# A change to a kernel

A Trainium2 kernel in Tile. Each change is traced through the code before it is run; then its result is given, and at the end why.

## The inputs

From the reference program:

~~~python
D_MODEL = 1024
BATCH = 1
SEQ = 2048
DEPTH = 1
DEC_BATCH = 8
DEC_SEQ = 4
PAST_LEN = 16384
PAGE_SIZE = 128
D_MIX = D_MODEL
GLA_HEADS = 4
GLA_DV = (D_MIX // 2) // GLA_HEADS
GLA_DK = GLA_DV // 2
GLA_KW = GLA_HEADS * GLA_DK
GLA_VW = GLA_HEADS * GLA_DV
GLA_GATE_RANK = 16
GLA_GATE_TAU = 16.0
SSD_INNER = D_MIX - GLA_VW
SSD_HEAD_DIM = 64
SSD_HEADS = SSD_INNER // SSD_HEAD_DIM
SSD_GROUPS = 2
SSD_STATE = 128
SSD_CONV = 4
SSD_CONV_CH = SSD_INNER + 2 * SSD_GROUPS * SSD_STATE
CHUNK = 64
MEM_LEN = 256
XA_HEADS = 4
XA_HEAD_DIM = D_MODEL // XA_HEADS
D_FF = -(-8 * D_MODEL // (3 * 256)) * 256
IN_SIZES = (GLA_KW, GLA_KW, GLA_VW, GLA_VW, GLA_GATE_RANK, SSD_INNER, SSD_CONV_CH, SSD_HEADS)
IN_COLS = sum(IN_SIZES)
EPS = 1e-6
kernel_name = 'hymba_gla_ssd_xmem_step'
~~~

The reference program's inputs, by name, type and shape:

~~~text
x_prompt: float32 [1, 2048, 1024]
x_sample: float32 [8, 4, 1024]
mem_prompt: float32 [1, 256, 1024]
state_gla: float32 [1, 8, 4, 64, 128]
state_ssm: float32 [1, 8, 8, 64, 128]
state_conv: float32 [1, 8, 3, 1024]
cache_mem_k: float32 [1, 8, 256, 4, 256]
cache_mem_v: float32 [1, 8, 256, 4, 256]
ln_mix_pre: float32 [1, 1024]
ln_mix_post: float32 [1, 1024]
w_in: float32 [1, 1024, 3096]
gla_gate_w2: float32 [1, 16, 256]
gla_gate_b: float32 [1, 256]
gla_norm_w: float32 [1, 128]
ssd_conv_w: float32 [1, 4, 1024]
ssd_conv_b: float32 [1, 1024]
ssd_dt_bias: float32 [1, 8]
ssd_A_log: float32 [1, 8]
ssd_D: float32 [1, 8]
ssd_norm_w: float32 [1, 512]
w_out: float32 [1, 1024, 1024]
ln_xa_pre: float32 [1, 1024]
ln_xa_post: float32 [1, 1024]
mem_norm_w: float32 [1, 1024]
w_xq: float32 [1, 1024, 1024]
w_xk: float32 [1, 1024, 1024]
w_xv: float32 [1, 1024, 1024]
w_xo: float32 [1, 1024, 1024]
ln_ffn_pre: float32 [1, 1024]
ln_ffn_post: float32 [1, 1024]
w_gate: float32 [1, 1024, 2816]
w_up: float32 [1, 1024, 2816]
w_down: float32 [1, 2816, 1024]
~~~

## The kernel

This version passes the check below. Parts that the changes do not touch are left out, as marked.

~~~python
from contextlib import ExitStack
import numpy as np
import concourse.bass as bass
import concourse.tile as tile
from concourse import mybir
from concourse._compat import with_exitstack
from concourse.masks import make_identity
F32 = mybir.dt.float32
F32R = mybir.dt.float32r
I32 = mybir.dt.int32
AF = mybir.ActivationFunctionType
ALU = mybir.AluOpType
PSUM = bass.MemoryType.PSUM
P = 128
D = 1024
KT = D // P
BT = 512
CH = 128
NS = 32
NR = 8
FF = 2816
FT = FF // P
EPS = 1e-6
MEM = 256
def f(ap):
    return ap.bitcast(F32)
@with_exitstack
def hymba_kernel(ctx: ExitStack, tc: tile.TileContext, a: dict, o: dict, dbg: dict | None = None):
# ... lines 29 to 31 left out
    NB = seq // BT
    NCH = BT // CH
    const = ctx.enter_context(tc.tile_pool(name="const", bufs=1))
    sctx = ctx.enter_context(ExitStack())
    samp = sctx.enter_context(tc.tile_pool(name="samp", bufs=1, side="right"))
    wp = ctx.enter_context(tc.tile_pool(name="wp", bufs=2))
    small = ctx.enter_context(tc.tile_pool(name="small", bufs=4))
    acc = ctx.enter_context(tc.tile_pool(name="acc", bufs=4, space=PSUM))
    mx = ctx.enter_context(tc.tile_pool(name="mx", bufs=4, space=PSUM))
    def mxt():
        return mx.tile([P, 512], F32, name="mx")
    def acct():
        return acc.tile([P, 512], F32, name="acc")
    mixT = tc.dram_tile([P, 8, seq], F32, name="mixT")
    def cload(name, shape, src, eng=None):
        t = const.tile(shape, F32, name=name)
        (eng or nc.scalar).dma_start(out=t, in_=src)
        return t
    ident = const.tile([P, P], F32, name="ident")
    make_identity(nc, ident)
    ones = const.tile([P, P], F32, name="ones")
    nc.vector.memset(ones, 1.0)
    onesr = const.tile([P, P], F32R, name="onesr")
    nc.vector.memset(f(onesr), 1.0)
    epst = const.tile([P, 1], F32, name="epst")
    nc.vector.memset(epst, EPS)
    nhalf = const.tile([P, 8], F32, name="nhalf")
# ... lines 59 to 63 left out
    def wload(src):
        raw = wp.tile([P, 1024], F32, name="wraw", bufs=3)
        nc.sync.dma_start(out=raw, in_=src)
        hi = wp.tile([P, 1024], F32R, name="whi")
        nc.scalar.activation(hi, raw, AF.Copy)
        lo = wp.tile([P, 1024], F32R, name="wlo")
        nc.vector.tensor_tensor(lo, raw, f(hi), op=ALU.subtract)
        return raw, hi, lo
    def three(ps, wh, wl, ah, al, start, stop):
        nc.tensor.matmul(ps, lhsT=wh, rhs=ah, start=start, stop=False)
        nc.tensor.matmul(ps, lhsT=wh, rhs=al, start=False, stop=False)
        nc.tensor.matmul(ps, lhsT=wl, rhs=ah, start=False, stop=stop)
    def rstd_of(ss, n, width, rows=P, cols=1):
        ms = small.tile([P, 8], F32, name="ms")
        nc.vector.tensor_scalar(ms[:rows, :cols], ss, 1.0 / width, EPS, op0=ALU.mult, op1=ALU.add)
        rs = small.tile([P, 8], F32, name=n)
        nc.gpsimd.tensor_tensor(out=rs[:rows, :cols], in0=ms[:rows, :cols], in1=nhalf[:rows, :cols], op=ALU.pow)
        return rs
    s_xbc = samp.tile([P, 8, NR, 7], F32, name="s_xbc")
    s_z = samp.tile([P, 4, NS], F32, name="s_z")
    s_g = samp.tile([P, 4, NS], F32, name="s_g")
    s_q = samp.tile([P, 2, NS], F32, name="s_q")
    s_k = samp.tile([P, 2, NS], F32, name="s_k")
    s_sp = samp.tile([40, NS], F32, name="s_sp")
    s_v = samp.tile([NS, 512], F32, name="s_v")
    nc.scalar.dma_start(out=s_xbc[:, :, :, 0:3], in_=a["state_conv"])
    gate_b = cload("gate_b", [P, 2], a["gla_gate_b"])
    w2 = cload("w2", [16, 256], a["gla_gate_w2"])
    glaw = cload("glaw", [P, 1], a["gla_norm_w"])
# ... lines 93 to 97 left out
    ssdw = cload("ssdw", [P, 4], a["ssd_norm_w"])
    ahead = const.tile([P, 8], F32, name="ahead")
    nc.scalar.activation(ahead, alog, AF.Exp)
    nc.vector.tensor_scalar(ahead, ahead, -1.0, None, op0=ALU.mult)
    triu = const.tile([P, P], F32, name="triu")
    nc.gpsimd.affine_select(out=triu, in_=ones, pattern=[[1, P]], compare_op=ALU.is_ge, fill=0.0, base=0, channel_multiplier=-1)
    maski = const.tile([P, P], I32, name="maski")
    nc.vector.tensor_copy(maski, triu)
    def fold(dst, ps):
        nc.vector.tensor_copy(dst, ps[0:32])
        for g in range(1, 4):
            nc.vector.tensor_tensor(dst, ps[32 * g:32 * g + 32], dst, op=ALU.add)
    def softplus(out, ps, pl, rows, n):
        w = 8 * n
        x = pl.tile([P, 32], F32, name="spx")[:rows, :w]
        nc.vector.tensor_tensor(x.rearrange("p (c h) -> p c h", h=8), ps.rearrange("p (c h) -> p c h", h=8),
                                dtb[:rows].unsqueeze(1).broadcast_to([rows, n, 8]), op=ALU.add)
        e = pl.tile([P, 32], F32, name="spe")[:rows, :w]
        nc.scalar.activation(e, x, AF.Abs)
        nc.scalar.activation(e, e, AF.Exp, scale=-1.0)
        s = pl.tile([P, 32], F32, name="sps")[:rows, :w]
# ... lines 119 to 122 left out
        p = pl.tile([P, 32], F32, name="spp")[:rows, :w]
        nc.vector.tensor_scalar(p, e, 2.0 / 17, 2.0 / 15, op0=ALU.mult, op1=ALU.add)
        for n_ in (13, 11, 9, 7, 5, 3, 1):
            nc.vector.tensor_tensor(p, p, e, op=ALU.mult)
            nc.vector.tensor_scalar(p, p, 2.0 / n_, None, op0=ALU.add)
        nc.vector.tensor_tensor(p, p, s, op=ALU.mult)
        nc.vector.scalar_tensor_tensor(out, x, 0.0, p, op0=ALU.max, op1=ALU.add)
    def logsig(out, ps, bias, pl, w):
        t = pl.tile([P, w], F32, name="lsg", bufs=1)
        nc.scalar.activation(t, ps, AF.Abs, bias=bias)
        nc.scalar.activation(t, t, AF.Exp, scale=-1.0)
        nc.scalar.activation(t, t, AF.Ln, bias=1.0)
        nc.vector.tensor_scalar(out, ps, bias, 0.0, op0=ALU.add, op1=ALU.min)
        nc.vector.tensor_tensor(out, out, t, op=ALU.subtract)
    wqk = tc.dram_tile([2, 4, P, 2, 512], F32, name="wqk")
    wvo = tc.dram_tile([2, 4, P, 2, 512], F32, name="wvo")
    with ExitStack() as mctx:
        pm = mctx.enter_context(tc.tile_pool(name="pm", bufs=1, side="right"))
        def mt_(shape, name, dt=F32, bufs=1):
            return pm.tile(shape, dt, name=name, bufs=bufs)
        ss = small.tile([P, 8], F32, name="ss")
# ... lines 144 to 148 left out
        ps = mxt()
# ... lines 150 to 163 left out
        Kh, Kl, Vh, Vl = (mt_([P, KT, MEM], n, F32R) for n in ("Kh", "Kl", "Vh", "Vl"))
        def features(unit, out, u, hi, lo):
            _, wh, wl = wload(unit)
            ps = acct()
            for kt in range(KT):
                k0 = kt * P
                three(ps[:, 0:MEM], wh[:, k0:k0 + P], wl[:, k0:k0 + P], mh[:, kt], ml[:, kt], kt == 0, kt == KT - 1)
            raw = mt_([P, MEM], "kraw", bufs=2)
            nc.scalar.copy(raw, ps[:, 0:MEM])
            nc.scalar.activation(hi[:, u], raw, AF.Copy)
            nc.vector.tensor_tensor(lo[:, u], raw, f(hi)[:, u], op=ALU.subtract)
            nc.gpsimd.dma_start(out=out[u * P:(u + 1) * P], in_=raw)
# ... lines 176 to 188 left out
        def fold_vo(n, h):
            pss = [acct() for _ in range(2)]
            _, wh, wl = wload(a["w_xo"][n, h])
            for mt in range(2):
                for d in range(2):
                    ms = slice(mt * P, (mt + 1) * P)
                    three(pss[mt], Vh[:, 2 * h + d, ms], Vl[:, 2 * h + d, ms], wh[:, d * 512:(d + 1) * 512], wl[:, d * 512:(d + 1) * 512], d == 0, d == 1)
            t = mt_([P, 2, 512], "fold2", bufs=2)
            for mt in range(2):
                nc.scalar.copy(t[:, mt], pss[mt])
            nc.gpsimd.dma_start(out=wvo[n, h], in_=t)
# ... lines 200 to 210 left out
    pa1 = lctx.enter_context(tc.tile_pool(name="pa1", bufs=1, reuse_waits="tile"))
    lpool = {}
    def left_pool(name):
        lpool[name] = lctx.enter_context(tc.tile_pool(name=name, bufs=1, reuse_waits="tile"))
    with ExitStack() as actx:
        def pool(name, bufs=1, **kw):
            return actx.enter_context(tc.tile_pool(name=name, bufs=bufs, side="right", **kw))
        pa = pool("pa", reuse_waits="tile")
        pstate = pool("pstate", reuse_waits="tile")
        carry = pstate.tile([P, 8, 3], F32, name="carry")
        nc.vector.memset(carry, 0.0)
        Sg = pstate.tile([P, 2, P], F32, name="Sg")
        nc.vector.memset(Sg, 0.0)
        Ss = pstate.tile([P, 512], F32, name="Ss")
        nc.vector.memset(Ss, 0.0)
        attms = []
        for i in range(2):
            am = pstate.tile([P, 4, P], F32, name=f"attm{i}")
            nc.vector.memset(am, 0.0)
            attms.append(am)
        bmask = pstate.tile([16, 8], F32, name="bmask")
        nc.vector.tensor_tensor(bmask, ident[:16, 0:8], ident[:16, 8:16], op=ALU.add)
        rmask = pstate.tile([P, BT], F32, name="rmask")
        nc.vector.memset(rmask, 1.0)
        for c in range(NCH):
            nc.vector.memset(rmask[:, c * CH:c * CH + 1], 0.0)
        rbs, xst = {}, {}
        def tokens(b):
            has_s = b == 0
            T = BT + (NS if has_s else 0)
            ss = small.tile([P, 8], F32, name="ss")
            for i in range(4):
                xt = pa1.tile([P, D], F32, name="xt", bufs=1)
                nc.scalar.dma_start(out=xt, in_=a["x"][b * BT + i * P:b * BT + (i + 1) * P, :])
                nc.scalar.activation(xt, xt, AF.Square, accum_out=ss[:, i:i + 1])
            rs = rstd_of(ss[:, 0:4], "rs", D, cols=4)
            rb = pa1.tile([P, T], F32, name="rb", bufs=1)
            ps = mxt()
            for i in range(4):
                dg = pa1.tile([P, P], F32, name="dg", bufs=2)
                nc.vector.tensor_scalar(dg, ident, rs[:, i:i + 1], None, op0=ALU.mult)
                nc.tensor.matmul(ps[:, i * P:(i + 1) * P], lhsT=ones, rhs=dg, start=True, stop=True)
            nc.scalar.copy(rb[:, 0:BT], ps)
            if has_s:
                xt = pa1.tile([P, D], F32, name="xt", bufs=1)
                nc.scalar.dma_start(out=xt[:NS], in_=a["xs"])
                sss = small.tile([P, 8], F32, name="ss")
                nc.scalar.activation(xt[:NS], xt[:NS], AF.Square, accum_out=sss[:NS, 0:1])
                rss = rstd_of(sss[:NS, 0:1], "rs", D, rows=NS)
                dg = pa1.tile([P, P], F32, name="dg", bufs=2)
                nc.vector.tensor_scalar(dg[:NS, :NS], ident[:NS, :NS], rss[:NS, 0:1], None, op0=ALU.mult)
                ps = mxt()
                nc.tensor.matmul(ps[:, :NS], lhsT=ones[:NS], rhs=dg[:NS, :NS], start=True, stop=True)
                nc.scalar.copy(rb[:, BT:T], ps[:, :NS])
            rbs[b] = rb
        def activations(b):
            has_s = b == 0
            T = BT + (NS if has_s else 0)
            rb = rbs.pop(b)
            xh, xl = [], []
            sx = None
            if has_s:
                sx = pa1.tile([P, 8, NS], F32, name="sx")
            for kt in range(KT):
                xr = pa1.tile([P, T], F32, name="xr", bufs=2)
                nc.scalar.dma_start(out=xr[:, 0:BT], in_=a["xT"][kt * P:(kt + 1) * P, b * BT:(b + 1) * BT])
                if has_s:
                    nc.scalar.dma_start(out=xr[:, BT:T], in_=a["xsT"][kt * P:(kt + 1) * P, :])
                nc.vector.scalar_tensor_tensor(xr, xr, gmix[:, kt:kt + 1], rb, op0=ALU.mult, op1=ALU.mult)
                h = pa1.tile([P, T], F32R, name=f"xh{kt}")
                nc.scalar.activation(h, xr, AF.Copy)
                l = pa1.tile([P, T], F32R, name=f"xl{kt}")
                nc.vector.tensor_tensor(l, xr, f(h), op=ALU.subtract)
                if has_s:
                    nc.gpsimd.tensor_copy(sx[:, kt], xr[:, BT:T])
                xh.append(h)
                xl.append(l)
            xst[b] = xh, xl, sx
        def block(b, ahead_of=None):
            has_s = b == 0
            T = BT + (NS if has_s else 0)
            segs = [(0, 272), (272, 544)] if has_s else [(0, 512)]
            xh, xl, sx = xst.pop(b)
            def fm(u):
                _, wh, wl = wload(a["w_in_fm"][u])
                pss = [acc.tile([P, 512], F32, name="acc") for _ in segs]
                for kt in range(KT):
                    k0 = kt * P
                    for si, (n0, n1) in enumerate(segs):
                        three(pss[si][:, :n1 - n0], wh[:, k0:k0 + P], wl[:, k0:k0 + P], xh[kt][:, n0:n1], xl[kt][:, n0:n1],
                              kt == 0, kt == KT - 1)
                if has_s:
                    return [(pss[0][:, 0:272], 0, 272, False), (pss[1][:, 0:240], 272, 512, False), (pss[1][:, 240:272], 0, 32, True)]
                return [(pss[0], 0, 512, False)]
            xc = []
            for i in range(8):
                pre = pa.tile([P, 3 + BT], F32, name="pre", bufs=2)
                nc.gpsimd.tensor_copy(pre[:, 0:3], carry[:, i])
                for pp, lo, hi, of_s in fm(i):
                    if of_s:
                        nc.scalar.copy(s_xbc[:, i, :, 3:7], pp.rearrange("p (r t) -> p r t", t=4))
                    else:
                        nc.scalar.copy(pre[:, 3 + lo:3 + hi], pp)
                nc.gpsimd.tensor_copy(carry[:, i], pre[:, BT:BT + 3])
                cv = pa.tile([P, BT], F32, name="cv", bufs=2)
                nc.vector.tensor_scalar(cv, pre[:, 0:BT], convw[:, i, 0:1], convb[:, i:i + 1], op0=ALU.mult, op1=ALU.add)
                for j in range(1, 4):
                    nc.vector.scalar_tensor_tensor(cv, pre[:, j:j + BT], convw[:, i, j:j + 1], cv, op0=ALU.mult, op1=ALU.add)
                t = pa.tile([P, BT], F32, name=f"xc{i}")
                nc.scalar.activation(t, cv, AF.Silu)
                xc.append(t)
            sp = pa.tile([40, BT], F32, name="sp")
            for pp, lo, hi, of_s in fm(20):
                dst = s_sp if of_s else sp
                nc.scalar.copy(dst[:, lo:hi], pp[0:40])
            ps = mxt()
            for c in range(NCH):
                nc.tensor.transpose(ps[:, c * 8:(c + 1) * 8], sp[32:40, c * CH:(c + 1) * CH], ident[32:40, 32:40])
            dt = pa.tile([P, 32], F32, name="dt")
            softplus(dt, ps[:, 0:32], pa, P, 4)
            dA = pa.tile([P, 32], F32, name="dA")
# ... lines 332 to 336 left out
            lcl = pa.tile([P, 64], F32, name="lcl")
            nc.vector.tensor_copy(lcl, ps[:, 0:64])
            lc, ll = lcl[:, 0:32], lcl[:, 32:64]
            wl_ = pa.tile([P, 64], F32, name="wl_")
# ... lines 341 to 344 left out
            hl = pa.tile([P, NCH, 16], F32R, name="hl")
# ... lines 346 to 351 left out
            lcT = pa.tile([16, BT], F32, name="lcT")
            nc.vector.tensor_copy(lcT, ps[0:16])
            em = pa.tile([P, 2, NCH], F32, name="em")
            el = pa.tile([P, 2, NCH], F32, name="el")
            ebl = pa.tile([P, 2, NCH], F32, name="ebl")
            dd = []
            for j in range(2):
                ps = mxt()
                nc.tensor.matmul(ps, lhsT=w2[:, j * P:(j + 1) * P], rhs=sp[0:16], start=True, stop=True)
                bj = pa.tile([P, BT], F32, name=f"bd{j}")
                logsig(bj, ps, gate_b[:, j:j + 1], pa, BT)
                nc.vector.tensor_tensor_scan(bj, rmask, bj, 0.0, op0=ALU.mult, op1=ALU.add)
                b3 = bj.rearrange("p (c t) -> p c t", t=CH)
                nc.scalar.activation(em[:, j], b3[:, :, 63], AF.Exp, scale=1.0 / 16)
                nc.scalar.activation(ebl[:, j], b3[:, :, CH - 1], AF.Exp, scale=1.0 / 16)
                nc.vector.tensor_tensor(el[:, j], b3[:, :, CH - 1], b3[:, :, 63], op=ALU.subtract)
                nc.scalar.activation(el[:, j], el[:, j], AF.Exp, scale=1.0 / 16)
                dj = pa.tile([P, BT], F32, name=f"bd{2 + j}")
                nc.vector.tensor_tensor(dj.rearrange("p (c t) -> p c t", t=CH), b3, b3[:, :, 63:64].broadcast_to([P, NCH, CH]), op=ALU.subtract)
                nc.scalar.activation(bj, dj, AF.Exp, scale=1.0 / 16)
                nc.scalar.activation(dj, dj, AF.Exp, scale=-1.0 / 16)
                dd.append((bj, dj))
# ... lines 374 to 377 left out
            zt = [pa.tile([P, BT], F32, name=f"z{i}") for i in range(4)]
            for i in range(4):
                for pp, lo, hi, of_s in fm(8 + i):
                    nc.scalar.activation((s_z[:, i] if of_s else zt[i])[:, lo:hi], pp, AF.Silu)
            for c in range(NCH):
                cs = slice(c * CH, (c + 1) * CH)
                R = pa.tile([16, 8, CH], F32R, name="R")
                nc.gpsimd.tensor_tensor(out=R, in0=lcT[:, cs].unsqueeze(1).broadcast_to([16, 8, CH]),
                                        in1=bmask.unsqueeze(2).broadcast_to([16, 8, CH]), op=ALU.mult)
                E = pa.tile([P, 8, CH], F32, name="E", bufs=1)
                M = pa.tile([P, 8, CH], F32, name="M", bufs=1)
# ... lines 389 to 400 left out
                cbm = pa.tile([P, 2, CH], F32, name="cbm")
# ... lines 402 to 410 left out
                xdt = pa.tile([P, 512], F32, name="xdt", bufs=1)
                v3 = lambda t: t.rearrange("p (h d) -> p h d", d=64)
                nc.vector.tensor_tensor(v3(xdt), v3(px), dt[:, c * 8:(c + 1) * 8].unsqueeze(2).broadcast_to([P, 8, 64]), op=ALU.mult)
                xw = pa.tile([P, 512], F32, name="xw", bufs=1)
# ... lines 415 to 418 left out
                Bt = pa.tile([P, 256], F32, name="Bt", bufs=1)
# ... lines 420 to 426 left out
                for j in range(4):
                    yt = pa.tile([P, CH], F32, name="yt", bufs=2)
# ... lines 429 to 431 left out
                for g in range(2):
                    nc.tensor.matmul(pS[:, g * 256:(g + 1) * 256], lhsT=Bt[:, g * P:(g + 1) * P], rhs=xw[:, g * 256:(g + 1) * 256], start=True, stop=True)
                nc.vector.tensor_tensor(v3(Ss), v3(Ss), ell[:, c * 8:(c + 1) * 8].unsqueeze(2).broadcast_to([P, 8, 64]), op=ALU.mult)
                nc.vector.tensor_tensor(Ss, Ss, pS, op=ALU.add)
            gt = pa.tile([P, 4, BT], F32, name="gt")
            for i in range(4):
                for pp, lo, hi, of_s in fm(12 + i):
                    nc.scalar.activation((s_g if of_s else gt)[:, i, lo:hi], pp, AF.Silu)
            q = pa.tile([P, 2, BT], F32, name="q")
            k = pa.tile([P, 2, BT], F32, name="k")
            for j in range(2):
                for pp, lo, hi, of_s in fm(16 + j):
                    if of_s:
                        nc.scalar.copy(s_q[:, j], pp)
# ... lines 446 to 453 left out
            v = [pa.tile([P, 512], F32, name=f"v{i}") for i in range(4)]
            pv = [acc.tile([P, 512], F32, name="acc") for i in range(4)]
# ... lines 456 to 473 left out
            if b + 1 < NB:
                activations(b + 1)
            else:
                lctx.close()
                left_pool("xm")
            osq = [pa.tile([P, BT], F32, name=f"bd{i}") for i in range(4)]
            for c in range(NCH):
                cs = slice(c * CH, (c + 1) * CH)
                am = attms[c % 2]
                Sp = pa.tile([P, 2, P], F32, name="Sp", bufs=1)
# ... lines 484 to 496 left out
                kt_ = pa.tile([P, 256], F32, name="kt_", bufs=1)
# ... lines 498 to 517 left out
                for j in range(2):
                    nc.vector.tensor_scalar(Sg[:, j], Sg[:, j], ebl[:, j, c:c + 1], None, op0=ALU.mult)
                    nc.vector.scalar_tensor_tensor(Sg[:, j], pS[:, j * P:(j + 1) * P], el[:, j, c:c + 1], Sg[:, j], op0=ALU.mult, op1=ALU.add)
            def norms():
                normed(zt, None, [(0, 1), (2, 3)], 4, 256, [ssdw[:, j:j + 1] for j in range(4)], b)
                normed([gt[:, h] for h in range(4)], osq, [(0,), (1,), (2,), (3,)], 0, 128, [glaw] * 4, b)
            return norms
        def normed(tiles, sqs, groups, first, width, gains, b):
            for g in groups:
                ps = mxt()
                for n, i in enumerate(g):
                    if sqs is None:
                        sq = pa.tile([P, BT], F32, name="ysq", bufs=2)
                        nc.gpsimd.tensor_tensor(out=sq, in0=tiles[i], in1=tiles[i], op=ALU.mult)
                    else:
                        sq = sqs[i]
                    hi = pa.tile([P, BT], F32R, name="sqh", bufs=2)
                    nc.scalar.activation(hi, sq, AF.Copy)
                    lo = pa.tile([P, BT], F32R, name="sql", bufs=2)
                    nc.gpsimd.tensor_tensor(out=lo, in0=sq, in1=f(hi), op=ALU.subtract)
                    nc.tensor.matmul(ps, lhsT=onesr, rhs=hi, start=n == 0, stop=False)
                    nc.tensor.matmul(ps, lhsT=onesr, rhs=lo, start=False, stop=n == len(g) - 1)
                r = pa.tile([P, BT], F32, name="nr", bufs=2)
                nc.scalar.activation(r, ps, AF.Ln, scale=1.0 / width, bias=epst)
                nc.scalar.activation(r, r, AF.Exp, scale=-0.5)
                for i in g:
                    mt = pa.tile([P, BT], F32, name="mt", bufs=2)
                    nc.vector.scalar_tensor_tensor(mt, tiles[i], gains[i], r, op0=ALU.mult, op1=ALU.mult)
                    nc.scalar.dma_start(out=mixT[:, first + i, b * BT:(b + 1) * BT], in_=mt)
# ... lines 547 to 559 left out
    samp2 = sctx.enter_context(tc.tile_pool(name="samp2", bufs=1, side="right"))
    mixS = samp2.tile([P, 8, NS], F32, name="mixS")
    rsel = samp2.tile([NS, NR], F32, name="rsel")
    rmk = samp2.tile([P, NR, NR, 4], F32, name="rmk")
    def sample_mixer():
      with ExitStack() as mctx:
        pm = mctx.enter_context(tc.tile_pool(name="sm", bufs=1, side="right", reuse_waits="tile"))
        def mt_(shape, name, dt=F32, bufs=1):
            return pm.tile(shape, dt, name=name, bufs=bufs)
# ... lines 569 to 587 left out
        def gla_state(r):
            t = mt_([P, 2, P], "Gs", bufs=2)
            nc.sync.dma_start(out=t, in_=a["state_gla"][r])
            return t
        def ssm_state(r):
            t = mt_([P, 512], "Ms", bufs=2)
            nc.sync.dma_start(out=t, in_=a["state_ssm"][r])
            return t
# ... lines 596 to 599 left out
        for i in range(8):
            c4 = cvs[:, i].rearrange("p (r t) -> p r t", t=4)
            nc.vector.tensor_scalar(c4, s_xbc[:, i, :, 0:4], convw[:, i, 0:1], convb[:, i:i + 1], op0=ALU.mult, op1=ALU.add)
            for j in range(1, 4):
                nc.vector.scalar_tensor_tensor(c4, s_xbc[:, i, :, j:j + 4], convw[:, i, j:j + 1], c4, op0=ALU.mult, op1=ALU.add)
        sxc = mt_([P, 8, NS], "sxc")
        nc.scalar.activation(sxc, cvs, AF.Silu)
        def sample_ssd():
            ps = mxt()
# ... lines 609 to 637 left out
            R = mt_([8, 8, NS], "sR")
# ... lines 639 to 641 left out
            M = mt_([NS, 8, NS], "sM")
# ... lines 643 to 700 left out
            for r in range(NR):
# ... lines 702 to 709 left out
                nc.vector.tensor_tensor(so, so, ps, op=ALU.add)
                nc.gpsimd.dma_start(out=o["ssm_s"][r], in_=so)
        def sample_gla():
            b = mt_([P, 2, NS], "gb")
            for j in range(2):
                ps = mxt()
                nc.tensor.matmul(ps[:, 0:NS], lhsT=w2[:, j * P:(j + 1) * P], rhs=s_sp[0:16], start=True, stop=True)
                logsig(b[:, j], ps[:, 0:NS], gate_b[:, j:j + 1], pm, NS)
                nc.vector.tensor_tensor_scan(b[:, j], rst, b[:, j], 0.0, op0=ALU.mult, op1=ALU.add)
            b4 = b.rearrange("p j (r t) -> p j r t", t=4)
            e1, e2, e3 = (mt_([P, 2, NS], f"ge{i}") for i in range(3))
# ... lines 721 to 751 left out
            ss = small.tile([P, 8], F32, name="ss")
# ... lines 753 to 798 left out
    def proj_fm(unit, ah, al, has_s):
        _, wh, wl = wload(unit)
        segs = [(0, 272), (272, 544)] if has_s else [(0, 512)]
        pss = [acct() for _ in segs]
        for kt in range(KT):
            k0 = kt * P
            for ps, (n0, n1) in zip(pss, segs):
                three(ps[:, :n1 - n0], wh[:, k0:k0 + P], wl[:, k0:k0 + P], ah[kt // 4][:, kt % 4, n0:n1], al[kt // 4][:, kt % 4, n0:n1],
                      kt == 0, kt == KT - 1)
        return [(ps[:, :n1 - n0], n0, n1) for ps, (n0, n1) in zip(pss, segs)]
    def norm_split(pool, src, rows, gain, hi, lo, c0):
        hn = pool.tile([P, D], F32, name="hn")
        ss = small.tile([P, 8], F32, name="ss")
# ... lines 812 to 814 left out
        for n in range(2):
# ... lines 816 to 819 left out
            t = pool.tile([P, 512], F32, name="t512", bufs=3)
# ... lines 821 to 825 left out
    def residual(pool, m, ss, rows, gain, x):
        st = small.tile([P, 8], F32, name="st")
        nc.vector.tensor_tensor(st[:rows, 0:1], ss[:rows, 0:1], ss[:rows, 1:2], op=ALU.add)
        rs = rstd_of(st[:rows, 0:1], "rs", D, rows=rows)
        nc.vector.scalar_tensor_tensor(m[:rows], m[:rows], rs[:rows, 0:1], gain[:rows], op0=ALU.mult, op1=ALU.mult)
        nc.vector.tensor_tensor(m[:rows], m[:rows], x[:rows], op=ALU.add)
    def keeper(pool, tiles, sss, rows=P):
        def done(n, i, ps):
            sl = slice(n * 512, (n + 1) * 512)
            nc.vector.tensor_copy(tiles[i][:rows, sl], ps[:rows])
            j = pool.tile([P, 512], F32, name="t512", bufs=3)
            nc.scalar.activation(j[:rows], ps[:rows], AF.Square, accum_out=sss[i][:rows, n:n + 1])
        return done
    def s_keeper(pool, t, ss):
        def done(n, ps):
            sl = slice(n * 512, (n + 1) * 512)
            fold(t[:NS, sl], ps)
            j = pool.tile([P, 512], F32, name="t512", bufs=3)
            nc.scalar.activation(j[:NS], t[:NS, sl], AF.Square, accum_out=ss[:NS, n:n + 1])
        return done
    xctx = ExitStack()
    px = xctx.enter_context(tc.tile_pool(name="px", bufs=1, side="right", reuse_waits="tile"))
    def post_gain(name):
        t = px.tile([P, D], F32, name="ga")
        nc.scalar.dma_start(out=t, in_=a[name].broadcast_to([P, D]))
        return t
    def halves(pool):
        return [pool.tile([P, 4, BT], F32R, name="a", bufs=4) for _ in range(2)]
    def split(hi, lo, raw):
        nc.scalar.activation(hi, raw, AF.Copy)
        nc.vector.tensor_tensor(lo, raw, f(hi), op=ALU.subtract)
    tok = lambda t: (lambda kt, i: t[kt // 4][:, kt % 4, i * P:(i + 1) * P])
    hdst = lambda b, i: hX[b * BT + i * P:b * BT + (i + 1) * P]
    hh, pp = {}, {}
    def x_mix(b):
        ah, al = halves(lpool["xm"]), halves(lpool["xm"])
        for kt in range(KT):
            raw = lpool["xm"].tile([P, BT], F32, name="raw", bufs=2)
            nc.scalar.dma_start(out=raw, in_=mixT[:, kt, b * BT:(b + 1) * BT])
            split(ah[kt // 4][:, kt % 4], al[kt // 4][:, kt % 4], raw)
        ht = [px.tile([P, D], F32, name="h", bufs=6) for _ in range(4)]
        sss = [small.tile([P, 8], F32, name="sq2", bufs=6) for _ in range(4)]
# ... lines 868 to 872 left out
        for i in range(4):
            x = px.tile([P, D], F32, name="x", bufs=1)
# ... lines 875 to 878 left out
    def x_scores(b):
        ph, pl = pp[b] = halves(px), halves(px)
        ah, al = hh.pop(b)
        def softmax(n, i, ps):
            sm = small.tile([P, 8], F32, name="sm")
            nm = small.tile([P, 8], F32, name="nm")
            p = px.tile([P, 2, MEM], F32, name="t512", bufs=3)
# ... lines 886 to 900 left out
    def x_values(b):
        ph, pl = pp.pop(b)
        at = [px.tile([P, D], F32, name="h", bufs=6) for _ in range(4)]
        sss = [small.tile([P, 8], F32, name="sq2", bufs=6) for _ in range(4)]
        proj_tm(wvo.rearrange("n u p k c -> n u p (k c)"), tok(ph), tok(pl), None, keeper(px, at, sss), None)
        ga = post_gain("ln_xa_post")
        for i in range(4):
            x = px.tile([P, D], F32, name="x", bufs=1)
            nc.scalar.dma_start(out=x, in_=hdst(b, i))
            residual(px, at[i], sss[i], P, ga, x)
            nc.scalar.dma_start(out=hdst(b, i), in_=at[i])
    def s_proj(units, act, out, ss):
        for n in range(2):
            ps = mxt()
            for u in range(4):
                w = ps_.tile([P, 1024], F32, name="sraw", bufs=3)
# ... lines 917 to 924 left out
            if ss is not None:
                j = px.tile([P, 512], F32, name="t512", bufs=3)
                nc.scalar.activation(j[:NS], out[:, sl], AF.Square, accum_out=ss[:NS, n:n + 1])
    def s_T(src, gain, scale):
        t = ps_.tile([P, KT, NS], F32, name="sT", bufs=2)
        ps = mxt()
        for kt in range(KT):
            nc.tensor.transpose(ps[:, kt * NS:(kt + 1) * NS], src[:, kt * P:(kt + 1) * P], ident[:NS, :NS])
        pv = ps[:, 0:KT * NS].rearrange("p (k t) -> p k t", t=NS)
        if gain is not None:
            nc.vector.tensor_tensor(t, pv, gain.unsqueeze(2).broadcast_to([P, KT, NS]), op=ALU.mult)
        else:
            nc.vector.tensor_scalar(t, pv, scale, None, op0=ALU.mult)
        return t
    sv = {}
    def s_mix():
        m = ps_.tile([NS, D], F32, name="s_h")
        ss = small.tile([P, 8], F32, name="sq2", bufs=6)
        s_proj(a["w_out"], mixS, m, ss)
        x = ps_.tile([NS, D], F32, name="s_x")
# ... lines 945 to 947 left out
        hn = ps_.tile([NS, D], F32, name="s_x")
        ss = small.tile([P, 8], F32, name="ss")
# ... lines 950 to 954 left out
    def s_query():
        q = ps_.tile([NS, D], F32, name="s_x")
        s_proj(a["w_xq"], sv["hT"], q, None)
        sv["qT"] = s_T(q, None, 1.0 / 16)
    def s_attend():
        q = sv["qT"]
        psc = mxt()
        for r in range(NR):
            qm = ps_.tile([P, KT, NS], F32, name="sqm", bufs=1)
            nc.vector.tensor_tensor(qm, q, rmk[:, r].rearrange("p s t -> p (s t)").unsqueeze(1).broadcast_to([P, KT, NS]), op=ALU.mult)
            for kt in range(KT):
                hd = kt // 2
                if kt % 4 == 0:
                    kr = ps_.tile([P, 4, MEM], F32, name="sraw", bufs=3)
# ... lines 969 to 971 left out
        nm = small.tile([P, 8], F32, name="nm")
        sm = small.tile([P, 8], F32, name="sm")
        nc.vector.tensor_reduce(nm[:, 0:1], psc[:, 0:MEM], axis=mybir.AxisListType.X, op=ALU.max, negate=True)
        p = ps_.tile([P, MEM], F32, name="sp_", bufs=1)
# ... lines 976 to 978 left out
        ps = mxt()
        for mt in range(2):
            nc.tensor.transpose(ps[:, mt * P:(mt + 1) * P], p[:, mt * P:(mt + 1) * P], ident)
        pT = ps_.tile([P, 8, NS], F32, name="spT", bufs=1)
        nc.vector.tensor_copy(pT, ps[:, 0:256].rearrange("p (k t) -> p k t", t=NS))
        po = mxt()
        for r in range(NR):
            pm_ = ps_.tile([P, 8, NS], F32, name="sqm", bufs=1)
            nc.vector.tensor_tensor(pm_, pT, rmk[:, r].rearrange("p s t -> p (s t)").unsqueeze(1).broadcast_to([P, 8, NS]), op=ALU.mult)
            for mt in range(2):
                vr = ps_.tile([P, D], F32, name="sraw", bufs=3)
# ... lines 990 to 993 left out
        ot = ps_.tile([P, MEM], F32, name="sp_", bufs=1)
        nc.vector.tensor_copy(ot, po[:, 0:256])
        ps = mxt()
        for j in range(2):
            nc.tensor.transpose(ps[:, j * P:(j + 1) * P], ot[:, j * P:(j + 1) * P], ident)
        so = ps_.tile([P, KT, NS], F32, name="sT", bufs=2)
        nc.vector.tensor_copy(so.rearrange("p (h j) t -> p j h t", j=2), ps[:, 0:256].rearrange("p (j h t) -> p j h t", j=2, t=NS))
        sv["oT"] = so
    def s_out():
        m = ps_.tile([NS, D], F32, name="s_x")
        ss = small.tile([P, 8], F32, name="sq2", bufs=6)
        s_proj(a["w_xo"], sv["oT"], m, ss)
        ga = post_gain("ln_xa_post")
        residual(px, m, ss, NS, ga, sv["h"])
        nc.scalar.dma_start(out=hXs, in_=m)
    fh = {}
    pf1 = None
    def hload(pool, b, i):
        rows = P if i < 4 else NS
        h = pool.tile([P, D], F32, name="h")
        nc.scalar.dma_start(out=h[:rows], in_=hX[b * BT + i * P:b * BT + (i + 1) * P] if i < 4 else hXs)
        return h, rows
    def f_norm(b):
        fh[b] = [[pf1.tile([P, 4, BT + NS], F32R, name="hf", bufs=4) for _ in range(2)] for _ in range(2)]
        for i in range(5 if b == 0 else 4):
            h, rows = hload(pf1, b, i)
            norm_split(pf1, h, rows, gff, *fh[b], i * P)
# ... lines 1021 to 1025 left out
    ps_ = xctx.enter_context(tc.tile_pool(name="ps", bufs=1, side="right", reuse_waits="tile"))
    for b in range(NB):
# ... lines 1028 to 1032 left out
        if b == NB - 1:
# ... lines 1034 to 1036 left out
            pf1 = ctx.enter_context(tc.tile_pool(name="pf1", bufs=1, reuse_waits="tile"))
# ... lines 1038 to 1041 left out
    pf = ctx.enter_context(tc.tile_pool(name="pf", bufs=1, side="right", reuse_waits="tile"))
    ga_ff = pf.tile([P, D], F32, name="ga_ff")
    nc.scalar.dma_start(out=ga_ff, in_=a["ln_ffn_post"].broadcast_to([P, D]))
    def fblock(b):
        has_s = b == 0
        n_t = 5 if has_s else 4
        hh, hl = fh.pop(b)
        gh, gl = [], []
        s_f = pf.tile([P, FT, NS], F32, name="s_f") if has_s else None
        for t in range(FT):
            if t % 4 == 0:
                n = min(4, FT - t)
                both = pf.tile([P, 4, BT + NS], F32R, name="a", bufs=11)
                gh.append(both)
                gl.append(pf.tile([P, 4, BT + NS], F32R, name="a", bufs=11) if n == 4 else None)
# ... lines 1057 to 1060 left out
            for (g_, n0, n1), (u_, _, _) in zip(pg, pu):
                s = pf1.tile([P, 512], F32, name="t512", bufs=3)[:, :n1 - n0]
# ... lines 1063 to 1068 left out
        def hip(kt, i):
            return gh[kt // 4][:, kt % 4, i * P:(i + 1) * P]
        def lop(kt, i):
            if gl[kt // 4] is None:
                return gh[kt // 4][:, 2 + kt % 4, i * P:(i + 1) * P]
            return gl[kt // 4][:, kt % 4, i * P:(i + 1) * P]
        if b < NB - 1:
            f_norm(b + 1)
        m = [pf.tile([P, D], F32, name="m", bufs=5) for _ in range(n_t)]
        sss = [small.tile([P, 8], F32, name="sq2", bufs=6) for _ in range(n_t)]
# ... lines 1079 to 1085 left out
def _fm(w):
    k, n = w.shape
    return np.ascontiguousarray(w.reshape(k // P, P, n // P, P).transpose(2, 1, 0, 3)).reshape(n // P, P, k)
def _tm(w):
    k, n = w.shape
    return np.ascontiguousarray(w.reshape(k // 256, 2, P, n // 512, 512).transpose(3, 0, 2, 1, 4)).reshape(n // 512, k // 256, P, 1024)
def _cols(g):
    return np.ascontiguousarray(g.reshape(-1, P).T)
# ... lines 1094 to 1121 left out
def out_shapes(seq):
    return {
        "y": (seq, D), "ys": (NS, D), "gla_p": (P, 2, P), "ssm_p": (P, 512), "conv_p": (P, 8, 3), "mk": (D, MEM), "mv": (D, MEM),
        "gla_s": (NR, P, 2, P), "ssm_s": (NR, P, 512), "conv_s": (P, 8, NR, 3),
    }
def unlay(r, seq):
    return (
        r["y"].reshape(1, seq, D), r["ys"].reshape(NR, 4, D),
        r["gla_p"].transpose(1, 0, 2).reshape(1, 1, 4, 64, P), r["ssm_p"].T.reshape(1, 1, 8, 64, P),
        r["conv_p"].transpose(2, 1, 0).reshape(1, 1, 3, D), r["mk"].T.reshape(1, 1, MEM, 4, 256), r["mv"].T.reshape(1, 1, MEM, 4, 256),
        r["gla_s"].transpose(0, 2, 1, 3).reshape(1, NR, 4, 64, P), r["ssm_s"].transpose(0, 2, 1).reshape(1, NR, 8, 64, P),
        r["conv_s"].transpose(2, 3, 1, 0).reshape(1, NR, 3, D),
    )
def kernel(**inputs):
# ... lines 1136 to 1141 left out
    for name, v in layout(inputs).items():
        arr = np.ascontiguousarray(v)
        arrays[f"in_{name}_dram"] = arr
        ins[name] = nc.dram_tensor(f"in_{name}_dram", arr.shape, mybir.dt.from_np(arr.dtype), kind="ExternalInput").ap()
    for name, shape in out_shapes(seq).items():
        outs[name] = nc.dram_tensor(f"out_{name}_dram", shape, F32, kind="ExternalOutput").ap()
# ... lines 1148 to 1153 left out
~~~

## The check

Each version is built for the chip and then run in the instruction-level simulator with its race detector on. The run must end, and the outputs must be finite and agree with the reference within bounds. A version can fail by a data race, a semaphore race, a deadlock, NaN or inf, wrong values, a read of memory that it has not written, or a refusal by the build. The simulator fills memory that was never written with NaN and refuses most reads of bytes that still belong to an earlier tile. Tile gives a tile its slot at its first write; tiles of one tag take their slots in the order in which the code first writes them, while other ready work may be reordered; a deadlock over slots is found when the kernel is built. The race detector takes semaphore waits and drains, with what follows from them, as order. Queue order serves between TensorE's matmuls and transposes, except in the row-tile case below; on another engine it does not order a compute instruction's write after an earlier compute instruction's read, whatever the distance. It also counts as data races, when nothing orders them, two engines on one PSUM bank and 32-partition quadrant, reads included; two matmuls from different row tiles of one tiling mode into one bank and quadrant; and two Pool instructions in which different Q7 cores both read or both write the same 16 partitions, the cores being counted from each operand's start partition. A wait on an engine's compute instruction covers its earlier compute instructions. Most reads of SBUF or PSUM bytes last written under another tensor's name are refused, padding included.

## Change 1, to the kernel above

~~~diff
--- before.py
+++ after.py
@@ -127,12 +127,13 @@
             nc.vector.tensor_scalar(p, p, 2.0 / n_, None, op0=ALU.add)
         nc.vector.tensor_tensor(p, p, s, op=ALU.mult)
         nc.vector.scalar_tensor_tensor(out, x, 0.0, p, op0=ALU.max, op1=ALU.add)
-    def logsig(out, ps, bias, pl, w):
-        t = pl.tile([P, w], F32, name="lsg", bufs=1)
-        nc.scalar.activation(t, ps, AF.Abs, bias=bias)
+    def logsig(out, pss, pl, w):
+        t = pl.tile([P, 2, w], F32, name="lsg", bufs=1)
+        for j, ps in enumerate(pss):
+            nc.scalar.activation(t[:, j], ps[:, 0:w], AF.Abs, bias=gate_b[:, j:j + 1])
+            nc.vector.tensor_scalar(out[:, j], ps[:, 0:w], gate_b[:, j:j + 1], 0.0, op0=ALU.add, op1=ALU.min)
         nc.scalar.activation(t, t, AF.Exp, scale=-1.0)
         nc.scalar.activation(t, t, AF.Ln, bias=1.0)
-        nc.vector.tensor_scalar(out, ps, bias, 0.0, op0=ALU.add, op1=ALU.min)
         nc.vector.tensor_tensor(out, out, t, op=ALU.subtract)
     wqk = tc.dram_tile([2, 4, P, 2, 512], F32, name="wqk")
     wvo = tc.dram_tile([2, 4, P, 2, 512], F32, name="wvo")
@@ -228,6 +229,13 @@
             am = pstate.tile([P, 4, P], F32, name=f"attm{i}")
             nc.vector.memset(am, 0.0)
             attms.append(am)
+        sel = pstate.tile([P, 4, 32], F32R, name="sel")
+        nc.vector.memset(f(sel), 0.0)
+        bsel = pstate.tile([64, 4, P], F32R, name="bsel")
+        for g in range(4):
+            nc.vector.memset(f(sel)[:, g, g:g + 1], 1.0)
+            nc.vector.tensor_copy(bsel[0:32, g], ident[0:32, g:g + 1].broadcast_to([32, P]))
+            nc.vector.tensor_copy(bsel[32:64, g], ident[32:64, 32 + g:33 + g].broadcast_to([32, P]))
         bmask = pstate.tile([16, 8], F32, name="bmask")
         nc.vector.tensor_tensor(bmask, ident[:16, 0:8], ident[:16, 8:16], op=ALU.add)
         rmask = pstate.tile([P, BT], F32, name="rmask")
@@ -302,7 +310,9 @@
                 if has_s:
                     return [(pss[0][:, 0:272], 0, 272, False), (pss[1][:, 0:240], 272, 512, False), (pss[1][:, 240:272], 0, 32, True)]
                 return [(pss[0], 0, 512, False)]
-            xc = []
+            xz = pa.tile([P, 12, BT], F32, name="xz")
+            xc = [xz[:, i] for i in range(8)]
+            zt = [xz[:, 8 + i] for i in range(4)]
             for i in range(8):
                 pre = pa.tile([P, 3 + BT], F32, name="pre", bufs=2)
                 nc.gpsimd.tensor_copy(pre[:, 0:3], carry[:, i])
@@ -312,17 +322,16 @@
                     else:
                         nc.scalar.copy(pre[:, 3 + lo:3 + hi], pp)
                 nc.gpsimd.tensor_copy(carry[:, i], pre[:, BT:BT + 3])
-                cv = pa.tile([P, BT], F32, name="cv", bufs=2)
+                cv = xc[i]
                 nc.vector.tensor_scalar(cv, pre[:, 0:BT], convw[:, i, 0:1], convb[:, i:i + 1], op0=ALU.mult, op1=ALU.add)
                 for j in range(1, 4):
                     nc.vector.scalar_tensor_tensor(cv, pre[:, j:j + BT], convw[:, i, j:j + 1], cv, op0=ALU.mult, op1=ALU.add)
-                t = pa.tile([P, BT], F32, name=f"xc{i}")
-                nc.scalar.activation(t, cv, AF.Silu)
-                xc.append(t)
             sp = pa.tile([40, BT], F32, name="sp")
             for pp, lo, hi, of_s in fm(20):
                 dst = s_sp if of_s else sp
                 nc.scalar.copy(dst[:, lo:hi], pp[0:40])
+            for h in range(2):
+                nc.scalar.activation(xz[:, 4 - 4 * h:8 - 4 * h], xz[:, 4 - 4 * h:8 - 4 * h], AF.Silu)
             ps = mxt()
             for c in range(NCH):
                 nc.tensor.transpose(ps[:, c * 8:(c + 1) * 8], sp[32:40, c * CH:(c + 1) * CH], ident[32:40, 32:40])
@@ -354,31 +363,38 @@
             em = pa.tile([P, 2, NCH], F32, name="em")
             el = pa.tile([P, 2, NCH], F32, name="el")
             ebl = pa.tile([P, 2, NCH], F32, name="ebl")
-            dd = []
+            bb = pa.tile([P, 4, BT], F32, name="bd")
+            pss = []
             for j in range(2):
                 ps = mxt()
                 nc.tensor.matmul(ps, lhsT=w2[:, j * P:(j + 1) * P], rhs=sp[0:16], start=True, stop=True)
-                bj = pa.tile([P, BT], F32, name=f"bd{j}")
-                logsig(bj, ps, gate_b[:, j:j + 1], pa, BT)
-                nc.vector.tensor_tensor_scan(bj, rmask, bj, 0.0, op0=ALU.mult, op1=ALU.add)
-                b3 = bj.rearrange("p (c t) -> p c t", t=CH)
-                nc.scalar.activation(em[:, j], b3[:, :, 63], AF.Exp, scale=1.0 / 16)
-                nc.scalar.activation(ebl[:, j], b3[:, :, CH - 1], AF.Exp, scale=1.0 / 16)
-                nc.vector.tensor_tensor(el[:, j], b3[:, :, CH - 1], b3[:, :, 63], op=ALU.subtract)
-                nc.scalar.activation(el[:, j], el[:, j], AF.Exp, scale=1.0 / 16)
-                dj = pa.tile([P, BT], F32, name=f"bd{2 + j}")
-                nc.vector.tensor_tensor(dj.rearrange("p (c t) -> p c t", t=CH), b3, b3[:, :, 63:64].broadcast_to([P, NCH, CH]), op=ALU.subtract)
-                nc.scalar.activation(bj, dj, AF.Exp, scale=1.0 / 16)
-                nc.scalar.activation(dj, dj, AF.Exp, scale=-1.0 / 16)
-                dd.append((bj, dj))
+                pss.append(ps)
+            logsig(bb[:, 0:2], pss, pa, BT)
+            for j in range(2):
+                nc.vector.tensor_tensor_scan(bb[:, j], rmask, bb[:, j], 0.0, op0=ALU.mult, op1=ALU.add)
+            b3 = bb[:, 0:2].rearrange("p j (c t) -> p (j c) t", t=CH)
+            e8 = lambda t: t.rearrange("p j c -> p (j c)")
+            nc.scalar.activation(e8(em), b3[:, :, 63], AF.Exp, scale=1.0 / 16)
+            nc.scalar.activation(e8(ebl), b3[:, :, CH - 1], AF.Exp, scale=1.0 / 16)
+            nc.vector.tensor_tensor(e8(el), b3[:, :, CH - 1], b3[:, :, 63], op=ALU.subtract)
+            nc.scalar.activation(el, el, AF.Exp, scale=1.0 / 16)
+            nc.vector.tensor_tensor(bb[:, 2:4].rearrange("p j (c t) -> p (j c) t", t=CH), b3, b3[:, :, 63:64].broadcast_to([P, 2 * NCH, CH]), op=ALU.subtract)
+            nc.scalar.activation(bb[:, 0:2], bb[:, 2:4], AF.Exp, scale=1.0 / 16)
+            nc.scalar.activation(bb[:, 2:4], bb[:, 2:4], AF.Exp, scale=-1.0 / 16)
+            dd = [(bb[:, j], bb[:, 2 + j]) for j in range(2)]
             if ahead_of:
                 ahead_of()
             if b + 1 < NB:
                 tokens(b + 1)
-            zt = [pa.tile([P, BT], F32, name=f"z{i}") for i in range(4)]
             for i in range(4):
                 for pp, lo, hi, of_s in fm(8 + i):
-                    nc.scalar.activation((s_z[:, i] if of_s else zt[i])[:, lo:hi], pp, AF.Silu)
+                    nc.scalar.copy((s_z[:, i] if of_s else zt[i])[:, lo:hi], pp)
+            gt = pa.tile([P, 4, BT], F32, name="gt")
+            for i in range(4):
+                for pp, lo, hi, of_s in fm(12 + i):
+                    nc.scalar.copy((s_g if of_s else gt)[:, i, lo:hi], pp)
+            nc.scalar.activation(xz[:, 8:12], xz[:, 8:12], AF.Silu)
+            nc.scalar.activation(gt, gt, AF.Silu)
             for c in range(NCH):
                 cs = slice(c * CH, (c + 1) * CH)
                 R = pa.tile([16, 8, CH], F32R, name="R")
@@ -433,10 +449,6 @@
                     nc.tensor.matmul(pS[:, g * 256:(g + 1) * 256], lhsT=Bt[:, g * P:(g + 1) * P], rhs=xw[:, g * 256:(g + 1) * 256], start=True, stop=True)
                 nc.vector.tensor_tensor(v3(Ss), v3(Ss), ell[:, c * 8:(c + 1) * 8].unsqueeze(2).broadcast_to([P, 8, 64]), op=ALU.mult)
                 nc.vector.tensor_tensor(Ss, Ss, pS, op=ALU.add)
-            gt = pa.tile([P, 4, BT], F32, name="gt")
-            for i in range(4):
-                for pp, lo, hi, of_s in fm(12 + i):
-                    nc.scalar.activation((s_g if of_s else gt)[:, i, lo:hi], pp, AF.Silu)
             q = pa.tile([P, 2, BT], F32, name="q")
             k = pa.tile([P, 2, BT], F32, name="k")
             for j in range(2):
@@ -476,7 +488,8 @@
             else:
                 lctx.close()
                 left_pool("xm")
-            osq = [pa.tile([P, BT], F32, name=f"bd{i}") for i in range(4)]
+            osq_ = pa.tile([P, 4, BT], F32, name="bd")
+            osq = [osq_[:, i] for i in range(4)]
             for c in range(NCH):
                 cs = slice(c * CH, (c + 1) * CH)
                 am = attms[c % 2]
@@ -519,31 +532,40 @@
                     nc.vector.tensor_scalar(Sg[:, j], Sg[:, j], ebl[:, j, c:c + 1], None, op0=ALU.mult)
                     nc.vector.scalar_tensor_tensor(Sg[:, j], pS[:, j * P:(j + 1) * P], el[:, j, c:c + 1], Sg[:, j], op0=ALU.mult, op1=ALU.add)
             def norms():
-                normed(zt, None, [(0, 1), (2, 3)], 4, 256, [ssdw[:, j:j + 1] for j in range(4)], b)
-                normed([gt[:, h] for h in range(4)], osq, [(0,), (1,), (2,), (3,)], 0, 128, [glaw] * 4, b)
+                normed(zt, None, [0, 0, 1, 1], 4, 256, [ssdw[:, j:j + 1] for j in range(4)], b)
+                normed([gt[:, h] for h in range(4)], osq, [0, 1, 2, 3], 0, 128, [glaw] * 4, b)
             return norms
         def normed(tiles, sqs, groups, first, width, gains, b):
-            for g in groups:
-                ps = mxt()
-                for n, i in enumerate(g):
-                    if sqs is None:
-                        sq = pa.tile([P, BT], F32, name="ysq", bufs=2)
-                        nc.gpsimd.tensor_tensor(out=sq, in0=tiles[i], in1=tiles[i], op=ALU.mult)
-                    else:
-                        sq = sqs[i]
-                    hi = pa.tile([P, BT], F32R, name="sqh", bufs=2)
-                    nc.scalar.activation(hi, sq, AF.Copy)
-                    lo = pa.tile([P, BT], F32R, name="sql", bufs=2)
-                    nc.gpsimd.tensor_tensor(out=lo, in0=sq, in1=f(hi), op=ALU.subtract)
-                    nc.tensor.matmul(ps, lhsT=onesr, rhs=hi, start=n == 0, stop=False)
-                    nc.tensor.matmul(ps, lhsT=onesr, rhs=lo, start=False, stop=n == len(g) - 1)
-                r = pa.tile([P, BT], F32, name="nr", bufs=2)
-                nc.scalar.activation(r, ps, AF.Ln, scale=1.0 / width, bias=epst)
-                nc.scalar.activation(r, r, AF.Exp, scale=-0.5)
-                for i in g:
-                    mt = pa.tile([P, BT], F32, name="mt", bufs=2)
-                    nc.vector.scalar_tensor_tensor(mt, tiles[i], gains[i], r, op0=ALU.mult, op1=ALU.mult)
-                    nc.scalar.dma_start(out=mixT[:, first + i, b * BT:(b + 1) * BT], in_=mt)
+            ps = mxt()
+            n = len(tiles)
+            for i in range(n):
+                if sqs is None:
+                    sq = pa.tile([P, BT], F32, name="ysq", bufs=2)
+                    nc.gpsimd.tensor_tensor(out=sq, in0=tiles[i], in1=tiles[i], op=ALU.mult)
+                else:
+                    sq = sqs[i]
+                hi = pa.tile([P, BT], F32R, name="sqh", bufs=2)
+                nc.scalar.activation(hi, sq, AF.Copy)
+                lo = pa.tile([P, BT], F32R, name="sql", bufs=2)
+                nc.gpsimd.tensor_tensor(out=lo, in0=sq, in1=f(hi), op=ALU.subtract)
+                g = groups[i]
+                nc.tensor.matmul(ps[0:32], lhsT=sel[:, g], rhs=hi, start=i == 0, stop=False)
+                nc.tensor.matmul(ps[0:32], lhsT=sel[:, g], rhs=lo, start=False, stop=i == n - 1)
+            r = pa.tile([32, BT], F32, name="nr")
+            nc.scalar.activation(r, ps[0:32], AF.Ln, scale=1.0 / width, bias=epst[0:32])
+            nc.scalar.activation(r, r, AF.Exp, scale=-0.5)
+            hl = pa.tile([64, BT], F32R, name="nrhl")
+            nc.scalar.activation(hl[0:32], r, AF.Copy)
+            nc.vector.tensor_tensor(hl[32:64], r, f(hl)[0:32], op=ALU.subtract)
+            pg = {}
+            for i in range(n):
+                g = groups[i]
+                if g not in pg:
+                    pg = {g: mxt()}
+                    nc.tensor.matmul(pg[g], lhsT=bsel[:, g], rhs=hl, start=True, stop=True)
+                mt = pa.tile([P, BT], F32, name="mt", bufs=2)
+                nc.vector.scalar_tensor_tensor(mt, tiles[i], gains[i], pg[g], op0=ALU.mult, op1=ALU.mult)
+                nc.scalar.dma_start(out=mixT[:, first + i, b * BT:(b + 1) * BT], in_=mt)
         tokens(0)
         activations(0)
         norms = None
@@ -602,6 +624,8 @@
             nc.vector.tensor_scalar(c4, s_xbc[:, i, :, 0:4], convw[:, i, 0:1], convb[:, i:i + 1], op0=ALU.mult, op1=ALU.add)
             for j in range(1, 4):
                 nc.vector.scalar_tensor_tensor(c4, s_xbc[:, i, :, j:j + 4], convw[:, i, j:j + 1], c4, op0=ALU.mult, op1=ALU.add)
+        nc.scalar.activation(s_z, s_z, AF.Silu)
+        nc.scalar.activation(s_g, s_g, AF.Silu)
         sxc = mt_([P, 8, NS], "sxc")
         nc.scalar.activation(sxc, cvs, AF.Silu)
         def sample_ssd():
@@ -711,10 +735,13 @@
                 nc.gpsimd.dma_start(out=o["ssm_s"][r], in_=so)
         def sample_gla():
             b = mt_([P, 2, NS], "gb")
+            pss = []
             for j in range(2):
                 ps = mxt()
                 nc.tensor.matmul(ps[:, 0:NS], lhsT=w2[:, j * P:(j + 1) * P], rhs=s_sp[0:16], start=True, stop=True)
-                logsig(b[:, j], ps[:, 0:NS], gate_b[:, j:j + 1], pm, NS)
+                pss.append(ps)
+            logsig(b, pss, pm, NS)
+            for j in range(2):
                 nc.vector.tensor_tensor_scan(b[:, j], rst, b[:, j], 0.0, op0=ALU.mult, op1=ALU.add)
             b4 = b.rearrange("p j (r t) -> p j r t", t=4)
             e1, e2, e3 = (mt_([P, 2, NS], f"ge{i}") for i in range(3))
~~~

### Trace

1. The hunks, in order.
- `logsig`: takes two PSUM tiles; tag `lsg` grows to [P, 2, w]; ScalarE and VectorE read each `ps` in a loop.
- New `sel` [P, 4, 32] F32R and `bsel` [64, 4, P] F32R in `pstate`.
- Tags `xc0..7`, `z0..3` and `cv` merge into one tile `xz` [P, 12, BT]; the convolution writes into `xz`; Silu runs in place on halves.
- Tags `bd0..3` merge into `bb` [P, 4, BT], tag `bd`; two `mx` tiles live at once.
- z and g are copied raw, the `gt` block moves ahead of the SSD loop, Silu follows in place.
- `osq_` reuses tag `bd`.
- `normed`: one accumulation into `ps[0:32]`, then `r` [32, BT], `hl` [64, BT] under tag `nrhl`, and a broadcast matmul through `bsel`.
- Silu on `s_z` and `s_g` moves to `sample_mixer`; `sample_gla` calls the new `logsig`.

2. Does the merge into `xz` close a cycle over slots? Before, `xc{i}` and `z{i}` had separate tags. Now one tag `xz` in `pa` has `bufs=1`, the pool default. `zt` is a slice of it, and `norms()` reads `zt` in `normed(zt, None, ...)`. `block` returns `norms` without calling it. The call site is `if ahead_of: ahead_of()`, inside the next block, after the gate code; `norms = None` before the loop fits that use. The driver loop itself is left out.

3. Trip b = 1. The first write of xz(1) is `nc.vector.tensor_scalar(cv, pre[:, 0:BT], ...)` for i = 0. It needs the slot of xz(0), released only after norms(0) has read `tiles[i]` for all four i. Program position alone is no cycle, since ready work may be reordered. The question is whether norms(0) needs something that waits on xz(1), through tags first written in code order.

4. norms(0) begins with `ps = mxt()`, tag `mx`, 4 slots. Its first write comes in code after all `mx` tiles of block 1 ahead of `ahead_of()`, and tiles of one tag are first written in code order. The first of those is written by `nc.tensor.transpose(ps[:, c * 8:(c + 1) * 8], sp[32:40, ...], ...)`, which needs sp(1).

5. sp(1) is written from `fm(20)`. `fm(20)` uses `wload` (tags `wraw`, `whi`, `wlo`) and `acc` tiles, each first written after those of `fm(0)` to `fm(7)` of block 1. With b = 1, `segs` has one entry, so each `fm` takes one `acc` tile of 4 slots.
- fm(0) is copied into pre#0, fm(1) into pre#1; `pre` has `bufs=2`.
- pre#0 is read by the convolution into `xc[0]`, which waits for xz(1)'s slot. So pre#0 and pre#1 stay held.
- pre#2's first write, `nc.gpsimd.tensor_copy(pre[:, 0:3], carry[:, i])`, waits for pre#0's release. The `acc` tile of fm(2) is therefore not evacuated.
- fm(2), fm(3), fm(4), fm(5) fill the four `acc` slots. fm(6) waits for one; fm(7) and fm(20) come behind it.

6. The chain: xz(1) first write → release of xz(0) → last read `scalar_tensor_tensor(mt, tiles[i], gains[i], pg[g], ...)` in norms(0) → its `mx` tiles → block 1's earlier `mx` tile → sp(1) → fm(20) → `acc` slot → pre#2 → pre#0's reader → xz(1) first write. The cycle is closed. In the kernel before the change, `zt` was first written after `ahead_of()`, and `xc{i}` was not read by `norms`, so that version had no such edge.

7. Tag `bd` gives a second cycle. osq_(0) is read by norms(0) as `sqs[i]`. bb(1) is first written in `logsig` by `nc.vector.tensor_scalar(out[:, j], ps[:, 0:w], ...)`, before `ahead_of()` in code, and needs the single `bd` slot held by osq_(0). The earlier version had the same shape: `bd{j}` for `bj` and for `osq`. That count has to be resolved. There, `bj`'s first write held one `mx` tile `ps`, and j = 1 a second. Norms(0) needs `mx` tiles first written after those, but two of the four slots stay free, so norms(0) can run past the blocked gate code. `logsig`'s ScalarE reads only need `lsg`. This corrects the opening claim: it is a wait, not a cycle. In the new code `pss` holds two slots; `normed` needs `ps`, released after the Ln, and then `pg` tiles one after the other. Two free slots suffice. Step 6 differs because there the `mx` predecessor cannot even be first written.

8. Does step 6 hang on the unseen driver? If norms(0) were called before block 1, `ahead_of` would have no use; the printed comment-free structure (`def block(b, ahead_of=None)`, `return norms`, `norms = None`) shows the hand-over to the next block. With seq 2048, NB = 4, so b = 1 exists. If `tokens`/`activations` matter, they use `pa1` and do not break the chain.

9. `gt` moved earlier: gt(1) is first written after `ahead_of()` in code, with norms(0) its last reader of gt(0). It waits, holding `acc` tiles of fm(12+i), none of which norms(0) needs. No cycle from this.

10. Operands in `normed`. `nc.vector.tensor_tensor(hl[32:64], r, f(hl)[0:32], ...)` has both SBUF inputs starting at partition 0; only the output starts at 32. `bsel[32:64, g]` is copied from `ident[32:64, 32 + g]`, so row 32+g is one; `bsel[:, g].T @ hl` gives hi[g] + lo[g] on all 128 partitions. `sel[:, g]` has ones in column g, so row g of `ps[0:32]` sums group g. All matmuls write the same 32 partitions, with `start` on i = 0 only. Unused rows hold 0, and ln(EPS) is finite. The final multiply has one PSUM tensor input, which is allowed.

11. `logsig`: ScalarE's Abs and VectorE's `tensor_scalar` read the same PSUM tile; Tile serialises two engines on one bank within a tensor. `out[:, j]` and `t[:, j]` are written for j = 0, 1 before the whole-tile ops.

12. Silu halves: h = 0 covers `xz[:, 4:8]`, h = 1 covers `xz[:, 0:4]`, all written by the convolution. `s_z` and `s_g` are written raw in block 0 and get one Silu each; their readers in `sample_ssd` and `sample_gla` are left out but defined after these lines.

13. Space per partition in `pa`: `cv` goes (−4 KiB), `lsg` +2 KiB, `nr` 4 → 2 KiB, `nrhl` +2 KiB, `sel` 512 B, `bsel` 2 KiB. Net growth is about 0.5 KiB; the total cannot be formed.

14. Weighing. The values trace correct, but the single `xz` slot ties norms(0), placed in the middle of block 1, to block 1's first convolution write. The cycle through `pre`, `acc` and `mx` holds on every schedule and should be found when the kernel is built. A refusal over space or the F32R writes is possible but not shown. The forecast is a deadlock over slots.

Verdict before the run: it deadlocks (chance of passing: 6 in 100).

### Result

The version deadlocked.

~~~text
DeadlockException: Deadlock detected!
Tile pre_3599 (needed by I-3600, InstTensorCopy from kernel.py::318) is waiting for a slot of tag 'pre' (without tag= or offset=, a tile's tag is its name) of pool 'pa' (bufs=2); all of that tag's slots are held by pre_3521, pre_3560.
Tile dg_4079 (needed by I-4080, InstTensorScalarPtr from kernel.py::259) is waiting for a slot of tag 'dg' (without tag= or offset=, a tile's tag is its name) of pool 'pa1' (bufs=2); all of that tag's slots are held by dg_4073, dg_4076.
Tile sqh_3967 (needed by I-3968, InstActivation from kernel.py::548) is waiting for a slot of tag 'sqh' (without tag= or offset=, a tile's tag is its name) of pool 'pa' (bufs=2); all of that tag's slots are held by sqh_3951, sqh_3959.
Tile xr_4925 (needed by I-4926, InstDMACopy from kernel.py::284) is waiting for a slot of tag 'xr' (without tag= or offset=, a tile's tag is its name) of pool 'pa1' (bufs=2); all of that tag's slots are held by xr_4911, xr_4918.
Tile xz_3520 (needed by I-3556, InstTensorScalarPtr from kernel.py::326) is waiting for a slot of tag 'xz' (without tag= or offset=, a tile's tag is its name) of pool 'pa' (bufs=1); all of that tag's slots are held by xz_1434.
Tile acc_3763 (needed by I-3764, InstMatmult from kernel.py::73) is waiting for a slot of tag 'acc' (without tag= or offset=, a tile's tag is its name) of pool 'acc' (bufs=4); all of that tag's slots are held by acc_3607, acc_3646, acc_3685, acc_3724.
Tile whi_3836 (needed by I-3837, InstActivation from kernel.py::68) is waiting for a slot of tag 'whi' (without tag= or offset=, a tile's tag is its name) of pool 'wp' (bufs=2); all of that tag's slots are held by whi_3759, whi_3798.
Tile wraw_4150 (needed by I-4151, InstDMACopy from kernel.py::66) is waiting for a slot of tag 'wraw' (without tag= or offset=, a tile's tag is its name) of pool 'wp' (bufs=3); all of that tag's slots are held by wraw_3834, wraw_4086, wraw_4118.
[cut]
~~~

## Trying a fix

Step 6 found it: xz_3520 waits for the one slot held by xz_1434, pre_3600 for pre_3521 and pre_3560, acc_3763 for its four holders. The repair must free `xz` before norms(0), so `zt` needs its own tag. The message is cut.

~~~diff
--- before.py
+++ after.py
@@ -311,7 +311,8 @@
                     return [(pss[0][:, 0:272], 0, 272, False), (pss[1][:, 0:240], 272, 512, False), (pss[1][:, 240:272], 0, 32, True)]
                 return [(pss[0], 0, 512, False)]
-            xz = pa.tile([P, 12, BT], F32, name="xz")
+            xz = pa.tile([P, 8, BT], F32, name="xz")
             xc = [xz[:, i] for i in range(8)]
-            zt = [xz[:, 8 + i] for i in range(4)]
+            zs = pa.tile([P, 4, BT], F32, name="zs")
+            zt = [zs[:, i] for i in range(4)]
             for i in range(8):
                 pre = pa.tile([P, 3 + BT], F32, name="pre", bufs=2)
@@ -394,5 +395,5 @@
                 for pp, lo, hi, of_s in fm(12 + i):
                     nc.scalar.copy((s_g if of_s else gt)[:, i, lo:hi], pp)
-            nc.scalar.activation(xz[:, 8:12], xz[:, 8:12], AF.Silu)
+            nc.scalar.activation(zs, zs, AF.Silu)
             nc.scalar.activation(gt, gt, AF.Silu)
             for c in range(NCH):
~~~

xz(0) now ends with block 0's SSD work, so block 1's convolution can start. The first write of `zs` follows `ahead_of()` in code, as `z{i}` did before. 16 KiB plus 8 KiB equals the former 24 KiB per partition. `bb` still waits for norms(0), but its two `mx` tiles leave two slots, which `normed` can use. The remaining risk is a fault that the deadlock hid, in space, left-out lines or the 32-row matmuls. Chance of passing: 83 in 100.

The patched version passed the check.

The run confirms that `xz` and `zs` as separate tags end the deadlock and fit; it was not made on a chip. The patch cures the fault and gives up only the shared tile: the Silu over z stays one instruction. "so `zt` needs its own tag" is too strong, since a second `xz` slot would also cut the wait, space permitting. That `xz`(0) "ends with block 0's SSD work" rests partly on left-out readers. The waiting `pre` tile is pre_3599; 3600 is the number of the instruction that needs it.

## Why change 1 failed

By the check's rules, a tag's tiles are first written in code order, and a slot passes on only after its last read. `norms` reads `zt` at `ahead_of()`, mid next block, and its first `mx` tile comes in code after that block's own, whose first write waits on the convolution through `pre` and `acc`. So a tile that holds `zt` cannot serve that block's first convolution with `bufs=1`. Before the change, `zt` had its own tags, first written after `ahead_of()`, and the printed `norms` did not read `xc{i}`.

On a chip. The build stops while the instructions are being ordered, so no program exists and nothing reaches a chip.

The trace in hindsight. The forecast was right, by the real cause: step 6 decided it, and steps 3 to 5 hold with it. Step 7 opens with "Tag `bd` gives a second cycle", which is false: the patched version keeps tag `bd` and `osq_` unchanged and passes; the step withdrew it itself. Step 13 counts `sel` and `bsel` under `pa`, but the code allocates both in `pstate`; its net of about 0.5 KiB holds only for the two pools together. Steps 2 and 8 rested on the left-out driver loop, and step 12 on left-out readers; the deadlock bears out the hand-over. The patched version settles, in the build and the simulator, the doubts on space, the F32R writes, `gt` and the values in `normed`.

To carry over. When several single-slot tags are merged into one Tile tile, the merged tile is held from the earliest first write to the latest last use, read or write. Check whether a reader deferred into the next block needs a pool tag whose earlier tiles in code order wait on that block's first write of the merged tile.
